# RG-LRU gate projections: neighbour half-tiles packed by on-chip DMA into one full-height operand

A Trainium2 kernel in raw Bass, reviewed for correctness before it was run.

## The reference

~~~python
import jax, jax.numpy as jnp
from jax import lax
import numpy as np
D_MODEL = 1024
BATCH = 1
SEQ = 512
DEPTH = 2
CHUNK = 64
LEFT_CHUNKS = 8
BAND = LEFT_CHUNKS + 1
N_HEADS = 16
HEAD_DIM = D_MODEL // N_HEADS
D_ATT = N_HEADS * HEAD_DIM
REL_CLIP = 128
N_REL = 2 * REL_CLIP + 1
D_RNN = ((4 * D_MODEL // 3 + 127) // 128) * 128
RNN_BLOCKS = 16
RNN_BLOCK_DIM = D_RNN // RNN_BLOCKS
CONV_WIDTH = 4
LRU_C = 8.0
D_FF = ((8 * D_MODEL // 3 + 127) // 128) * 128
EPS = 1e-6
IN_SPLITS = (D_RNN, 2 * D_RNN, 2 * D_RNN + D_ATT, 2 * D_RNN + 2 * D_ATT,
             2 * D_RNN + 3 * D_ATT, 2 * D_RNN + 3 * D_ATT + D_MODEL)
D_IN = 2 * D_RNN + 3 * D_ATT + 2 * D_MODEL
kernel_name = "hybrid_rglru_chunkattn_macaron"
def rms_norm(x, g):
    xf = x.astype(jnp.float32)
    ms = jnp.mean(xf * xf, axis=-1, keepdims=True)
    return (xf * lax.rsqrt(ms + EPS) * g.astype(jnp.float32)).astype(x.dtype)
def swiglu(h, w_gate, w_up, w_down):
    return (jax.nn.silu(h @ w_gate) * (h @ w_up)) @ w_down
def causal_depthwise_conv(x, w, b):
    S = x.shape[1]
    xp = jnp.pad(x, ((0, 0), (CONV_WIDTH - 1, 0), (0, 0)))
    out = b
    for j in range(CONV_WIDTH):
        out = out + xp[:, j:j + S] * w[j]
    return out
def block_diag_linear(x, w, b):
    B, S, _ = x.shape
    xb = x.reshape(B, S, RNN_BLOCKS, RNN_BLOCK_DIM)
    return jnp.einsum('bshi,hij->bshj', xb, w).reshape(B, S, D_RNN) + b
def rg_lru(x, w_a, b_a, w_x, b_x, lam):
    r = jax.nn.sigmoid(block_diag_linear(x, w_a, b_a).astype(jnp.float32))
    i = jax.nn.sigmoid(block_diag_linear(x, w_x, b_x).astype(jnp.float32))
    log_a = -LRU_C * r * jax.nn.softplus(-lam.astype(jnp.float32))
    a = jnp.exp(log_a)
    inp = jnp.sqrt(-jnp.expm1(2.0 * log_a)) * (i * x.astype(jnp.float32))
    def combine(left, right):
        a_l, b_l = left
        a_r, b_r = right
        return a_l * a_r, a_r * b_l + b_r
    _, h = lax.associative_scan(combine, (a, inp), axis=1)
    return h.astype(x.dtype)
def rel_bias_index():
    q_pos = np.arange(CHUNK)[:, None]
    k_pos = np.arange(BAND * CHUNK)[None, :] - LEFT_CHUNKS * CHUNK
    return np.clip(q_pos - k_pos, -REL_CLIP, REL_CLIP) + REL_CLIP
def chunked_attention(q, k, v, rel_table):
    B, S, H, Dh = q.shape
    N = S // CHUNK
    qc = q.reshape(B, N, CHUNK, H, Dh)
    pad = ((0, 0), (LEFT_CHUNKS, 0), (0, 0), (0, 0), (0, 0))
    kp = jnp.pad(k.reshape(B, N, CHUNK, H, Dh), pad)
    vp = jnp.pad(v.reshape(B, N, CHUNK, H, Dh), pad)
    band_idx = np.arange(N)[:, None] + np.arange(BAND)[None, :]
    kb = kp[:, band_idx].reshape(B, N, BAND * CHUNK, H, Dh)
    vb = vp[:, band_idx].reshape(B, N, BAND * CHUNK, H, Dh)
    valid = np.repeat(band_idx >= LEFT_CHUNKS, CHUNK, axis=1)
    bias = rel_table.astype(jnp.float32)[:, rel_bias_index()]
    s = jnp.einsum('bnqhd,bnkhd->bhnqk', qc, kb).astype(jnp.float32) * (HEAD_DIM ** -0.5)
    s = s + bias[None, :, None]
    s = jnp.where(valid[None, None, :, None, :], s, -1e30)
    p = jax.nn.softmax(s, axis=-1).astype(v.dtype)
    o = jnp.einsum('bhnqk,bnkhd->bnqhd', p, vb)
    return o.reshape(B, S, H * Dh)
def setup_inputs(seed: int = 0) -> dict:
    key = jax.random.key(seed)
    ks = jax.random.split(key, 32)
    nrm = lambda k, shape, scale: jax.random.normal(k, shape, jnp.float32) * scale
    gain = lambda k, shape: 1.0 + 0.02 * jax.random.normal(k, shape, jnp.float32)
    u = jax.random.uniform(ks[9], (DEPTH, D_RNN), jnp.float32, minval=0.9, maxval=0.999)
    a0 = u ** (1.0 / LRU_C)
    return {
        "x": nrm(ks[0], (BATCH, SEQ, D_MODEL), 1.0),
        "norm_ffn1": gain(ks[1], (DEPTH, D_MODEL)),
        "ffn1_w_gate": nrm(ks[2], (DEPTH, D_MODEL, D_FF), D_MODEL ** -0.5),
        "ffn1_w_up": nrm(ks[3], (DEPTH, D_MODEL, D_FF), D_MODEL ** -0.5),
        "ffn1_w_down": nrm(ks[4], (DEPTH, D_FF, D_MODEL), D_FF ** -0.5),
        "norm_mix": gain(ks[5], (DEPTH, D_MODEL)),
        "w_in": nrm(ks[6], (DEPTH, D_MODEL, D_IN), D_MODEL ** -0.5),
        "gate_bias": nrm(ks[7], (DEPTH, 2 * D_MODEL), 0.01),
        "conv_w": nrm(ks[8], (DEPTH, CONV_WIDTH, D_RNN), CONV_WIDTH ** -0.5),
        "conv_b": nrm(ks[10], (DEPTH, D_RNN), 0.01),
        "rg_w_a": nrm(ks[11], (DEPTH, RNN_BLOCKS, RNN_BLOCK_DIM, RNN_BLOCK_DIM), RNN_BLOCK_DIM ** -0.5),
        "rg_b_a": nrm(ks[12], (DEPTH, D_RNN), 0.01),
        "rg_w_x": nrm(ks[13], (DEPTH, RNN_BLOCKS, RNN_BLOCK_DIM, RNN_BLOCK_DIM), RNN_BLOCK_DIM ** -0.5),
        "rg_b_x": nrm(ks[14], (DEPTH, D_RNN), 0.01),
        "rg_lambda": jnp.log(a0) - jnp.log1p(-a0),
        "w_up_a": nrm(ks[15], (DEPTH, D_RNN, D_MODEL), D_RNN ** -0.5),
        "q_gain": gain(ks[16], (DEPTH, HEAD_DIM)),
        "k_gain": gain(ks[17], (DEPTH, HEAD_DIM)),
        "rel_table": nrm(ks[18], (DEPTH, N_HEADS, N_REL), 0.1),
        "w_up_b": nrm(ks[19], (DEPTH, D_ATT, D_MODEL), D_ATT ** -0.5),
        "w_out": nrm(ks[20], (DEPTH, D_MODEL, D_MODEL), D_MODEL ** -0.5),
        "norm_ffn2": gain(ks[21], (DEPTH, D_MODEL)),
        "ffn2_w_gate": nrm(ks[22], (DEPTH, D_MODEL, D_FF), D_MODEL ** -0.5),
        "ffn2_w_up": nrm(ks[23], (DEPTH, D_MODEL, D_FF), D_MODEL ** -0.5),
        "ffn2_w_down": nrm(ks[24], (DEPTH, D_FF, D_MODEL), D_FF ** -0.5),
    }
def reference(x, norm_ffn1, ffn1_w_gate, ffn1_w_up, ffn1_w_down, norm_mix, w_in, gate_bias,
              conv_w, conv_b, rg_w_a, rg_b_a, rg_w_x, rg_b_x, rg_lambda, w_up_a,
              q_gain, k_gain, rel_table, w_up_b, w_out,
              norm_ffn2, ffn2_w_gate, ffn2_w_up, ffn2_w_down):
    B, S, _ = x.shape
    for l in range(DEPTH):
        x = x + 0.5 * swiglu(rms_norm(x, norm_ffn1[l]), ffn1_w_gate[l], ffn1_w_up[l], ffn1_w_down[l])
        h = rms_norm(x, norm_mix[l])
        proj = h @ w_in[l]
        xr, yr, q, k, v, g_a, g_b = jnp.split(proj, IN_SPLITS, axis=-1)
        hr = rg_lru(causal_depthwise_conv(xr, conv_w[l], conv_b[l]),
                    rg_w_a[l], rg_b_a[l], rg_w_x[l], rg_b_x[l], rg_lambda[l])
        y_a = (jax.nn.gelu(yr) * hr) @ w_up_a[l]
        qh = rms_norm(q.reshape(B, S, N_HEADS, HEAD_DIM), q_gain[l])
        kh = rms_norm(k.reshape(B, S, N_HEADS, HEAD_DIM), k_gain[l])
        vh = v.reshape(B, S, N_HEADS, HEAD_DIM)
        y_b = chunked_attention(qh, kh, vh, rel_table[l]) @ w_up_b[l]
        gates = jnp.concatenate([g_a, g_b], axis=-1) + gate_bias[l]
        gate_a = jax.nn.sigmoid(gates[..., :D_MODEL])
        gate_b = jax.nn.sigmoid(gates[..., D_MODEL:])
        x = x + (gate_a * y_a + gate_b * y_b) @ w_out[l]
        x = x + 0.5 * swiglu(rms_norm(x, norm_ffn2[l]), ffn2_w_gate[l], ffn2_w_up[l], ffn2_w_down[l])
    return x
_drawn_inputs = setup_inputs
def setup_inputs(seed=0):
    import zlib
    import numpy as np
    out = dict(_drawn_inputs(seed))
    spreads = {}
    factors = {'norm_ffn1': 4.392,
     'norm_mix': 5.79,
     'gate_bias': 8.0,
     'rg_b_a': 23.293,
     'rg_b_x': 8.0,
     'q_gain': 8.0,
     'k_gain': 8.0,
     'rel_table': 7.362,
     'norm_ffn2': 4.984,
     'conv_b': 3.129}
    for name, (base, spread) in spreads.items():
        noise = np.random.default_rng([zlib.crc32(name.encode()), seed]).standard_normal(out[name].shape)
        drawn = base * np.exp(spread * noise) if base else spread * noise
        out[name] = __import__('jax').numpy.asarray(drawn.astype(out[name].dtype))
    for name, factor in factors.items():
        out[name] = (out[name] * factor).astype(out[name].dtype)
    return out
~~~

## The kernel before

This version passed the check below.

Parts that the change does not touch are left out, as marked.

~~~python
from contextlib import ExitStack
import numpy as np
import concourse.bass as bass
from concourse import mybir
F32, F32R = mybir.dt.float32, mybir.dt.float32r
ACT, ALU = mybir.ActivationFunctionType, mybir.AluOpType
P = 128
D, S, DEPTH = 1024, 512, 2
HEADS, HD, CHUNK = 16, 64, 64
REL_CLIP, CONV, LRU_C, EPS = 128, 4, 8.0, 1e-6
RNN = ((4 * D // 3 + P - 1) // P) * P
RB = RNN // 16
FF = ((8 * D // 3 + P - 1) // P) * P
KD, KR, KF, KS = D // P, RNN // P, FF // P, S // P
PAIR = 2 * P
TURNS = FF // PAIR
SLOTS, AHEAD = 4, 3
IDLE_TURNS = (16, 4)
CW = 4 * PAIR
XR0, YR0, Q0 = 0, RNN, 2 * RNN
K0, V0, G0 = Q0 + D, Q0 + 2 * D, Q0 + 3 * D
HALF = P // 2
def rg_blocks():
    blocks = []
    for m in range(KR):
        below, above = m * P % RB, -(m + 1) * P % RB
        if 0 < below <= HALF and 0 < above <= HALF:
            blocks += [(m, [(0, m, 0, P)]), (m, [(0, m - 1, HALF, P), (1, m + 1, 0, HALF)]),
                       (m, [(1, m, 0, P)]), (m, [(0, m + 1, 0, HALF), (1, m - 1, HALF, P)])]
        else:
            blocks += [(m, [(g, k, 0, P)]) for g in range(2) for k in (m - 1, m, m + 1) if 0 <= k < KR]
    return blocks
BLOCKS = rg_blocks()
BPC = CW // P - 1
RG_CHUNKS = -(-len(BLOCKS) // BPC)
def rg_at(m, g):
    return [n for n, (of, parts) in enumerate(BLOCKS) if of == m and any(p[0] == g for p in parts)]
G8 = [(0, 4), (4, 8)]
G22 = [(0, 4), (4, 8), (8, 12), (12, 16), (16, 20), (20, 22)]
G11A = [(0, 4), (4, 8), (8, 11)]
G11B = [(0, 3), (3, 6), (6, 9), (9, 11)]
UP_A = [G11A, G11A, G11B, G11B]
XR_CHUNKS = (KR // 2) * len(G8) + 1
FFN_CHUNKS = TURNS * 4 + (KD // 2) * len(G22)
MIX_CHUNKS = 2 * XR_CHUNKS + RG_CHUNKS + sum(map(len, UP_A)) + 2 * KD + 2 * KD + KD + KD + KD
CHUNKS = 2 * FFN_CHUNKS + MIX_CHUNKS
BEFORE_ATTENTION = FFN_CHUNKS + MIX_CHUNKS - 3 * KD
PAR, NPAR = {}, 0
for _name, _n in (("ffn1_next", KD), ("mix", KD), ("ffn2", KD), ("gate", 2 * KD), ("conv_w", CONV * KR),
# ... lines 50 to 52 left out
RELW = 2 * REL_CLIP + 1
RELPAD = 3 * P - 1
RELROW = 5 * P
SCRATCH = 2048
LINE = 512
SMALL_END = 200
TURNED = [(0, KS * P, (0,)), (KS * P, KS * P, (1, 3)), (2 * KS * P, 2 * P, (2,))]
LATE, EARLY = (2, 3), (1, 0)
ENDS = [(0, KD // 2), (KD // 2, KD - 2), (KD - 2, KD - 1), (KD - 1, KD)]
BANDS_HELD = 3
HALF_LN2 = 0.5 * float(np.log(2.0))
TINY = 1e-37
PER_TURN = {"hi_made": 4, "lo_made": 4, "chunk_begun": 4, "for_dve": 4, "silu_made": 2, "to_split": 2,
# ... lines 66 to 75 left out
class Counts:
# ... lines 77 to 90 left out
    def next(self, sem, by=1):
        self.step(sem, by)
        return self.now(sem)
    def enter(self, kind, table, reg, first=0):
        self.open[kind] = (table, first, {n: c.n for n, c in self.all.items()})
        for n, c in self.all.items():
# ... lines 97 to 106 left out
def trunk(nc, x_in, w_gate1, w_up1, w_down1, w_in, rg_band, w_up_a, w_up_b, w_out, w_gate2, w_up2, w_down2,
          params, rel_rev, first_gain, out):
    rel_rows = nc.dram_tensor("rel_rows", (DEPTH * HEADS, RELROW), F32)
    rel_band = nc.dram_tensor("rel_band", (DEPTH * HEADS, P, S), F32)
    ctx = ExitStack()
    with ctx:
        def sb(name, shape, dt=F32):
            return ctx.enter_context(nc.sbuf_tensor(name, shape, dt))
        def views(*parts):
            made = []
            with ExitStack() as scope:
                for n, (name, shape, dt) in enumerate(parts):
                    made.append(scope.enter_context(nc.sbuf_tensor(name, shape, dt)))
            return made
        def sem(name):
            return ctx.enter_context(nc.semaphore(name))
# ... lines 123 to 137 left out
        raw = sb("raw", [P, SLOTS, CW])
        whi, wlo = sb("whi", [P, SLOTS, CW], F32R), sb("wlo", [P, SLOTS, CW], F32R)
        tmp = sb("tmp", [P, 2, S])
        square = sb("square", [P, 2, S])
        rstd = square[:, 0, :]
        rstd_mix = sb("rstd_mix", [P, S])
        square_hi, square_lo = sb("square_hi", [P, 2, S], F32R), sb("square_lo", [P, 2, S], F32R)
        R = KR * S
        act_hi, act_lo, gate, _ = views(("act_hi", [P, KF, S], F32R), ("act_lo", [P, KF, S], F32R),
                                        ("gate", [P, 2, S], F32), ("pad_f", [P, 2048 - 8], F32))
        u, u_hi, u_lo, r = views(("u", [P, KR, S], F32), ("u_hi", [P, KR, S], F32R), ("u_lo", [P, KR, S], F32R),
                                 ("r", [P, KR, S], F32))
        _, scan, y = views(("pad_a", [P, R], F32), ("scan", [P, KR, S], F32), ("y", [P, KR, S], F32))
        ya_hi, _, ya_lo = views(("ya_hi", [P, KR, S], F32R), ("pad_b", [P, 2 * R], F32), ("ya_lo", [P, KR, S], F32R))
        TRI, N = P * (KS * (KS + 1) // 2), KD * S
        q, k, ya_out, gb_out, v, p0, p1, pt0, band2, pt1_tail = views(
            ("q", [P, KD, S], F32), ("k", [P, KD, S], F32), ("ya_out", [P, KD, S], F32), ("gb_out", [P, KD, S], F32),
            ("v", [P, KS, D], F32), ("p0", [P, TRI], F32), ("p1", [P, TRI], F32), ("pt0", [P, TRI], F32),
            ("band2", [P, S], F32), ("pt1_tail", [P, TRI - 2 * S], F32))
        o_hi, o_lo = views(("o_hi", [P, KD, S], F32R), ("o_lo", [P, KD, S], F32R))
        _, m_hi, m_lo = views(("pad_h", [P, 4 * N], F32), ("m_hi", [P, KD, S], F32R), ("m_lo", [P, KD, S], F32R))
        x_tok, _, rel_t = views(("x_tok", [P, KS, D], F32), ("pad_r", [P, 4 * N + KS * D + 3 * TRI - KS * D], F32),
                                ("rel_t", [DEPTH * HEADS, RELROW], F32))
        prob = [p0, p1]
        qk = [q, k]
        pt = [[pt0[:, at:at + width] for at, width, _ in TURNED],
              [square[:, 0, :], square[:, 1, :], pt1_tail[:, :]]]
        bias_of = [tmp[:, 0, :], tmp[:, 1, :], band2[:, :]]
        ps = ctx.enter_context(nc.psum_tensor("ps", [P, 8, S], F32))
        hi_made, lo_made, chunk_begun = sem("hi_made"), sem("lo_made"), sem("chunk_begun")
        raw_loaded = [sem(f"raw_loaded{s}") for s in range(SLOTS)]
        for_act, for_dve = sem("for_act"), sem("for_dve")
        bank_read = [sem(f"bank_read{b}") for b in range(8)]
        silu_made = sem("silu_made")
        square_made, square_used, rstd_made = sem("square_made"), sem("square_used"), sem("rstd_made")
        square_split = sem("square_split")
        norm_hi, norm_split = sem("norm_hi"), sem("norm_split")
        halves_done = sem("halves_done")
        to_split, split_hi, split_lo = sem("to_split"), sem("split_hi"), sem("split_lo")
        conv_begun, conv_step, gated, tanh_made = sem("conv_begun"), sem("conv_step"), sem("gated"), sem("tanh_made")
        logs_made, diff_made, drive_made = sem("logs_made"), sem("diff_made"), sem("drive_made")
        scan_step, soft_step = sem("scan_step"), sem("soft_step")
        lam_exp, decay_made = sem("lam_exp"), sem("decay_made")
        gelu_made, qk_made, qk_rstd = sem("gelu_made"), sem("qk_made"), sem("qk_rstd")
        scored, exp_made, inv_made = sem("scored"), sem("exp_made"), sem("inv_made")
        late_prob, early_prob = sem("late_prob"), sem("early_prob")
        turned, heads_out = [sem(f"turned{e}") for e in range(2)], sem("heads_out")
        gb_made, gb_act, ga_act = sem("gb_made"), sem("gb_act"), sem("ga_act")
        col_turned, xr_scaled = sem("col_turned"), sem("xr_scaled")
        band_masked = sem("band_masked")
        band_loaded = [sem(f"band_loaded{n}") for n in range(BANDS_HELD)]
        par_loaded = sem("par_loaded")
        counted = {
            "hi_made": hi_made, "lo_made": lo_made, "chunk_begun": chunk_begun, "for_act": for_act,
            "silu_made": silu_made, "for_dve": for_dve, "square_made": square_made, "square_used": square_used, "square_split": square_split, "norm_hi": norm_hi, "norm_split": norm_split,
             "halves_done": halves_done,
            "rstd_made": rstd_made,
            "to_split": to_split, "split_hi": split_hi, "split_lo": split_lo, "conv_begun": conv_begun,
            "conv_step": conv_step, "gated": gated, "tanh_made": tanh_made, "logs_made": logs_made,
            "diff_made": diff_made, "drive_made": drive_made, "scan_step": scan_step, "soft_step": soft_step,
            "lam_exp": lam_exp, "decay_made": decay_made, "gelu_made": gelu_made, "qk_made": qk_made,
            "qk_rstd": qk_rstd, "scored": scored, "exp_made": exp_made, "inv_made": inv_made,
            "late_prob": late_prob, "early_prob": early_prob, "heads_out": heads_out,
            "gb_made": gb_made, "gb_act": gb_act, "ga_act": ga_act, "col_turned": col_turned, "xr_scaled": xr_scaled,
            "band_masked": band_masked, "par_loaded": par_loaded,
            **{f"turned{e}": turned[e] for e in range(2)},
            **{f"bank_read{b}": bank_read[b] for b in range(8)},
            **{f"raw_loaded{s}": raw_loaded[s] for s in range(SLOTS)},
# ... lines 206 to 217 left out
        STARTS = {"lo_made": SLOTS}
# ... lines 219 to 222 left out
        XR_T, RG_T, YR_T, G_T, UA_T, QK_T = np.cumsum([0, KR, 2 * KR, KR, KD, KD]).tolist()
        V_BANKS = [4, 5, 2, 3, 6, 4, 5, 7]
        UB_T, OUT_T = 0, KD
        TURN_BANK, OUT_BANK, GB_BANK = ((4, 5), (1, 3), (4, 5)), 6, 7
# ... lines 227 to 232 left out
        def _(sp):
            C = counts(lo_made=0)
            place = [0]
            def load(src, shape):
                s = place[0] % SLOTS
                place[0] += 1
                sp.wait_ge(lo_made, C.next(lo_made))
                n = int(np.prod(shape))
                dst = raw[:, s, 0:n].rearrange("p (a b) -> p a b", a=shape[0]) if len(shape) == 2 else raw[:, s, 0:n]
                sp.dma_start(dst, src).then_inc(raw_loaded[s], 16)
            def rows(w, kt):
                return w.rearrange("l (k p) n -> p (l k) n", p=P)
            def pairs(w, kt, l, col, n_pairs, groups):
                v_ = rows(w, kt)
                for j in range(n_pairs):
                    for a, b in (groups[j] if isinstance(groups[0], list) else groups):
                        load(v_[:, bass.ds(l * kt + a, b - a), col + j * PAIR:col + (j + 1) * PAIR], (b - a, PAIR))
            def ffn(w_gate, w_up, w_down, l, behind_first=None):
                g_, u_ = rows(w_gate, KD), rows(w_up, KD)
                if behind_first:
                    for w in (g_, u_):
                        for a, b in G8:
                            load(w[:, bass.ds(l * KD + a, 4), 0:PAIR], (4, PAIR))
                            if w is g_ and a == 0:
                                behind_first()
                first = 1 if behind_first else 0
                with sp.Fori(first, TURNS) as i:
                    C.enter("turn", PER_TURN, i, first)
                    for w in (g_, u_):
                        for a, b in G8:
                            load(w[:, bass.ds(l * KD + a, 4), bass.ds(i * PAIR, PAIR)], (4, PAIR))
                    C.leave("turn", TURNS)
                pairs(w_down, KF, l, 0, KD // 2, G22)
            def x_in_tiles():
                x_t = x_in.rearrange("b (t p) d -> p (b t) d", p=P)
                for part in range(2):
                    at = slice(part * D // 2, (part + 1) * D // 2)
                    for n in range(KS):
                        sp.dma_start(x_tok[:, n, at], x_t[:, n, at]).then_inc(x_loaded[part * KS + n], 16)
            for l in range(DEPTH):
                final = l == DEPTH - 1
                if l:
                    sp.wait_ge(par_free, l)
                    sp.dma_start(par[:, :].rearrange("p (a n) -> p a n", a=1),
                                 params.rearrange("l p n -> p l n")[:, bass.ds(l, 1), :]).then_inc(par_loaded, 16)
                ffn(w_gate1, w_up1, w_down1, l, None if l else x_in_tiles)
                win = rows(w_in, KD)
                for base, band in ((XR0, False), (0, True), (YR0, False)):
                    if band:
                        bands = rg_band.rearrange("l p n -> p l n")
                        for c in range(RG_CHUNKS):
                            n = min(BPC, len(BLOCKS) - c * BPC) * P
                            load(bands[:, bass.ds(l, 1), c * BPC * P:c * BPC * P + n], (1, n))
                    else:
                        pairs(w_in, KD, l, base, KR // 2, G8)
                        load(win[:, bass.ds(l * KD, KD), base + (KR - 1) * P:base + KR * P], (KD, P))
                pairs(w_in, KD, l, G0, KD // 2, G8)
                pairs(w_up_a, KR, l, 0, KD // 2, UP_A)
                pairs(w_in, KD, l, Q0, KD, G8)
                sp.wait_ge(band_masked, C.next(band_masked))
                sp.wait_ge(rel_stored, 32)
                def band_of(head):
                    n = head % BANDS_HELD
                    rows_ = rel_band[:, :, :].rearrange("h p n -> p h n")[:, bass.ds(l * HEADS + head, 1), :]
# ... lines 297 to 305 left out
                for t in range(KD + 1):
# ... lines 307 to 310 left out
                    if t >= 2:
                        sp.wait_ge(exp_made, C.next(exp_made, 2 * KS))
                        for head in range(BANDS_HELD + 2 * (t - 2), min(BANDS_HELD + 2 * (t - 1), HEADS)):
                            band_of(head)
# ... lines 315 to 323 left out
            for c, (a, b) in enumerate(ENDS):
                for n in range(2):
                    sp.wait_ge(out_made[n], c + 1)
                    sp.dma_start(out_t[:, n * half:(n + 1) * half, a * P:b * P],
                                 y_tok[:, n * half:(n + 1) * half, a * P:b * P]).then_inc(out_stored, 16)
            sp.wait_ge(out_stored, 2 * len(ENDS) * 16)
        @block.gpsimd
        def _(pool):
            C = counts()
            nc.gpsimd.memset(soft[:, 0, :], 0.0).then_inc(lo_made, SLOTS)
            nc.gpsimd.memset(soft[:, 1, :], 0.0).then_inc(square_used, 2)
            nc.gpsimd.memset(ident[:, :], 0.0).then_inc(consts_made, 1)
            nc.gpsimd.memset(ones[:, :].bitcast(F32), 1.0).then_inc(chunk_begun, AHEAD)
            nc.gpsimd.memset(ones_head[:, :].bitcast(F32), 0.0).then_inc(consts_made, 1)
            pool.wait_ge(consts_made, 2)
# ... lines 339 to 343 left out
            pool.wait_ge(consts_made, 5)
            def lo(c, s):
                pool.wait_ge(hi_made, c + 1)
                nc.gpsimd.tensor_tensor(wlo[:, s, :], raw[:, s, :], whi[:, s, :].bitcast(F32), ALU.subtract
# ... lines 348 to 369 left out
        def _(act):
            C = counts()
            place = [0]
            def ring(n=1):
                for _ in range(n):
                    s = place[0] % SLOTS
                    place[0] += 1
                    act.wait_ge(chunk_begun, C.next(chunk_begun))
                    act.wait_ge(raw_loaded[s], C.next(raw_loaded[s], 16))
                    nc.scalar.activation(whi[:, s, :], raw[:, s, :], ACT.Copy).then_inc(hi_made, C.made(hi_made))
            def col(name, j=0):
                return par[:, PAR[name] + j:PAR[name] + j + 1]
            def read(b, dst, func, **how):
                act.wait_ge(for_act, C.next(for_act))
                nc.scalar.activation(dst, ps[:, b, :], func, **how).then_inc(bank_read[b], C.made(bank_read[b]))
            def hi_of(dst, src):
                act.wait_ge(to_split, C.next(to_split))
                nc.scalar.activation(dst, src, ACT.Copy).then_inc(split_hi, C.made(split_hi))
            def squared(t, src):
                act.wait_ge(square_used, C.next(square_used))
# ... lines 390 to 404 left out
            def high(t, src, gain):
                nc.scalar.activation(h_hi[:, t, :], src, ACT.Identity, scale=gain).then_inc(split_hi, C.made(split_hi))
            def renewed(t, b, gain):
                C.step(bank_read[b])
                act.wait_ge(bank_read[b], C.now(bank_read[b]))
                high(t, x[:, t, :], gain)
                squared(t, x[:, t, :])
            def ffn(gains, ends=False, first=None, behind=None, ahead=2):
                sum_high()
                ring(ahead)
# ... lines 415 to 646 left out
        def _(dve):
            C = counts(square_used=2)
            def col(name, j=0):
                return par[:, PAR[name] + j:PAR[name] + j + 1]
            def lo_of(dst, src, hi):
                dve.wait_ge(split_hi, C.next(split_hi))
                nc.vector.tensor_tensor(dst, src, hi.bitcast(F32), ALU.subtract).then_inc(split_lo, C.made(split_lo))
            def added(t):
                dve.wait_ge(square_made, C.next(square_made, 2 if t == 1 else 1))
                if t > 1:
                    dve.wait_ge(square_used, C.now(square_used))
                nc.vector.tensor_tensor(square[:, t % 2, :], square[:, t % 2, :], square[:, (t + 1) % 2, :], ALU.add
                                        ).then_inc(square_used, C.made(square_used))
            def low(t, src, gain):
                dve.wait_ge(split_hi, C.next(split_hi))
                nc.vector.scalar_tensor_tensor(h_lo[:, t, :], src, gain, h_hi[:, t, :].bitcast(F32), ALU.mult,
                                               ALU.subtract).then_inc(split_lo, C.made(split_lo))
            def summed(t):
                if t >= 2:
# ... lines 666 to 675 left out
            def renewed(t, gain):
# ... lines 677 to 680 left out
                summed(t)
            def ffn(gain, ends=False, behind=None):
                with dve.Fori(0, TURNS) as i:
                    C.enter("turn", PER_TURN, i)
# ... lines 685 to 688 left out
                    for m in range(2):
                        dve.wait_ge(split_lo, C.now(split_lo, 1 - m))
                        dve.wait_ge(for_dve, C.next(for_dve))
                        nc.vector.tensor_tensor(tmp[:, m, :], ps[:, 2 + m, :], rstd, ALU.mult
# ... lines 693 to 739 left out
            for l in range(DEPTH):
# ... lines 741 to 743 left out
                neg, z, c, e = (soft[:, n, :] for n in range(4))
                nc.vector.tensor_scalar(neg, lam, -1.0, None, ALU.mult).then_inc(soft_step, C.made(soft_step))
                dve.wait_ge(soft_step, C.now(soft_step))
                nc.vector.tensor_tensor(z, neg, lam, ALU.max).then_inc(soft_step, C.made(soft_step))
                C.step(bank_read[4])
                dve.wait_ge(rstd_made, C.next(rstd_made))
                def decays():
                    dve.wait_ge(lam_exp, C.next(lam_exp))
                    nc.vector.tensor_scalar(c, z, 2.0, None, ALU.add).then_inc(soft_step, C.made(soft_step))
                    dve.wait_ge(soft_step, C.now(soft_step))
                    nc.vector.reciprocal(c, c).then_inc(soft_step, C.made(soft_step))
# ... lines 755 to 758 left out
                    dve.wait_ge(soft_step, C.now(soft_step))
                    nc.vector.tensor_scalar(e, c, 1.0 / 17, None, ALU.mult).then_inc(soft_step, C.made(soft_step))
                    dve.wait_ge(soft_step, C.now(soft_step))
                    for n in range(15, 1, -2):
# ... lines 763 to 766 left out
                    dve.wait_ge(soft_step, C.now(soft_step))
                    nc.vector.tensor_scalar(neg, neg, 0.0, LRU_C, ALU.max, ALU.mult).then_inc(soft_step, C.made(soft_step))
                    dve.wait_ge(soft_step, C.now(soft_step))
                    nc.vector.scalar_tensor_tensor(decay[:, 0, :], e, 2 * LRU_C, neg, ALU.mult, ALU.add
# ... lines 771 to 799 left out
                            ins.then_inc(bank_read[b], C.made(bank_read[b]))
                for t in range(0, KR, 2):
                    both = range(t, min(t + 2, KR))
                    for n in both:
                        xr_out(mix_bank(XR_T + n))
                    dve.wait_ge(xr_scaled, C.now(xr_scaled))
                    if t == 2:
                        dve.wait_ge(col_turned, C.next(col_turned))
                        nc.vector.tensor_copy(rstd_col[:, :], ps[:, 1, 0:S:P]).then_inc(bank_read[1], C.made(bank_read[1]))
                    for n in both:
                        conv(n)
                    for n in both:
                        lo_of(u_lo[:, n, :], u[:, n, :], u_hi[:, n, :])
                for m in range(KR):
                    C.step(bank_read[mix_bank(RG_T + 2 * m)])
                    C.step(bank_read[mix_bank(RG_T + 2 * m + 1)])
                    dve.wait_ge(bank_read[mix_bank(RG_T + 2 * m + 1)], C.now(bank_read[mix_bank(RG_T + 2 * m + 1)]))
                    nc.vector.tensor_tensor(u[:, m, :], u[:, m, :], gate[:, m % 2, :], ALU.mult
                                            ).then_inc(gated, C.made(gated))
                def yr_out(t):
                    scaled(y[:, t, :], mix_bank(YR_T + t))
                def ga_out(t):
                    scaled(ya_out[:, t, :], mix_bank(G_T + t))
                for m in range(KR + 3):
                    if m in (3, 7, 11):
# ... lines 825 to 847 left out
                for t in range(KR):
# ... lines 849 to 857 left out
                    if t + 2 < KR:
                        dve.wait_ge(split_lo, C.now(split_lo))
                        gated_h(t + 2)
                dve.wait_ge(split_lo, C.now(split_lo))
                nc.vector.memset(bias_of[0][0:CHUNK, S - CHUNK:S], -1e30)
                nc.vector.memset(bias_of[1][0:CHUNK, S - CHUNK:S], -1e30)
# ... lines 864 to 894 left out
                qk_scaled(2 * KD - 1)
                def biased(t, blocks):
                    if blocks is LATE:
                        for head in (2 * t, 2 * t + 1):
                            n = head % BANDS_HELD
                            dve.wait_ge(band_loaded[n], C.next(band_loaded[n], 32))
                    for i in blocks:
                        for e in range(2):
# ... lines 903 to 912 left out
                            nc.vector.tensor_tensor_reduce(prob[e][:, tri(i):tri(i + 1)], ps[:, b, part],
                                                           bias_of[(2 * t + e) % BANDS_HELD][:, S - (i + 1) * P:S], -1.0,
                                                           3e38, ALU.add, ALU.min, mx[:, e, i:i + 1]
                                                           ).then_inc(bank_read[b], C.made(bank_read[b]))
                def inverted(blocks):
                    at = slice(min(blocks), max(blocks) + 1)
                    dve.wait_ge(exp_made, C.next(exp_made, 2 * len(blocks)))
                    nc.vector.reciprocal(inv[:, :, at], total[:, :, at]).then_inc(inv_made, C.made(inv_made))
                def normalised(blocks, ready):
                    dve.wait_ge(inv_made, C.now(inv_made))
                    for i in blocks:
# ... lines 924 to 943 left out
                for t in range(KD):
# ... lines 945 to 955 left out
                    if t + 1 < KD:
                        inverted(EARLY)
                        normalised(EARLY, early_prob)
                    dve.wait_ge(split_hi, C.next(split_hi))
                    nc.vector.tensor_tensor(o_lo[:, t, :], ps[:, OUT_BANK, :], o_hi[:, t, :].bitcast(F32), ALU.subtract
                                            ).then_inc(bank_read[OUT_BANK], C.made(bank_read[OUT_BANK]))
# ... lines 962 to 972 left out
                for t in range(KD):
                    lo_of(m_lo[:, t, :], tmp[:, t % 2, :], m_hi[:, t, :])
                    if t + 2 < KD:
                        dve.wait_ge(split_lo, C.now(split_lo))
                        merged(t + 2)
                for t in range(KD):
# ... lines 979 to 990 left out
        def _(pe):
            C = counts(square_used=2)
            place = [0]
            begun = [True]
            def chunk():
# ... lines 996 to 999 left out
                return s
            def product(b, w_hi, w_lo, x_hi, x_lo, start, stop):
                ins = pe.matmul(ps[:, b, :], w_hi, x_lo, start=start, stop=False)
                if not begun[0]:
                    ins.then_inc(chunk_begun, C.made(chunk_begun))
                    begun[0] = True
                pe.matmul(ps[:, b, :], w_hi, x_hi, start=False, stop=False)
                return pe.matmul(ps[:, b, :], w_lo, x_hi, start=False, stop=stop)
            def columns(s, at, m):
                return whi[:, s, at + m * P:at + (m + 1) * P], wlo[:, s, at + m * P:at + (m + 1) * P]
            def pair(groups, kt, banks, hi, lo, ready, wait, behind=None):
                for g, (a, z) in enumerate(groups):
                    s = chunk()
                    for m, b in enumerate(banks):
                        if g == 0:
                            pe.wait_ge(bank_read[b], C.now(bank_read[b]))
                        for kk in range(a, z):
                            if wait and m == 0:
                                pe.wait_ge(split_lo, C.next(split_lo))
                            ins = product(b, *columns(s, (kk - a) * PAIR, m), hi[:, kk, :], lo[:, kk, :],
                                          kk == 0, kk == kt - 1)
# ... lines 1021 to 1023 left out
                    if behind:
                        behind(g)
            def single(b, hi, lo, ready):
                s = chunk()
                pe.wait_ge(bank_read[b], C.now(bank_read[b]))
# ... lines 1029 to 1079 left out
            def x_turned(part):
                for n in range(KS):
                    pe.wait_ge(x_loaded[part * KS + n], 16)
                    for t in range(part * KD // 2, (part + 1) * KD // 2):
                        ins = pe.transpose(ps[:, t, n * P:(n + 1) * P], x_tok[:, n, t * P:(t + 1) * P], ident[:, :])
                        if n == KS - 1:
                            ins.then_inc(for_act, C.made(for_act))
                            C.step(bank_read[t])
                    if not part and n < KS - 1:
# ... lines 1089 to 1091 left out
            for l in range(DEPTH):
# ... lines 1093 to 1099 left out
                        pe.wait_ge(rstd_made, C.next(rstd_made))
                        pe.wait_ge(bank_read[1], C.now(bank_read[1]))
                        for n in range(KS):
                            at = slice(n * P, (n + 1) * P)
                            ins = pe.transpose(ps[:, 1, at], rstd_mix[:, at], ident[:, :])
                        ins.then_inc(col_turned, C.made(col_turned))
                        C.step(bank_read[1])
                for t in range(0, KR - 1, 2):
                    pair(G8, KD, (mix_bank(XR_T + t), mix_bank(XR_T + t + 1)), h_hi, h_lo, for_dve, t == 0,
                         {0: norm_behind, 2: columns_turned}.get(t))
                single(mix_bank(XR_T + KR - 1), h_hi, h_lo, for_dve)
                seen = 0
                for n, (m, parts) in enumerate(BLOCKS):
                    if n % BPC == 0:
                        s = chunk()
                    while seen <= max(kk for _, kk, _, _ in parts):
                        pe.wait_ge(split_lo, C.next(split_lo))
                        seen += 1
                    for g, _, _, _ in parts:
                        b = mix_bank(RG_T + 2 * m + g)
                        if n == rg_at(m, g)[0]:
                            pe.wait_ge(bank_read[b], C.now(bank_read[b]))
                    if len(parts) == 2:
                        pe.wait_ge(halves_done, C.now(halves_done))
                    at = slice(n % BPC * P, (n % BPC + 1) * P)
                    for i, (w, u_) in enumerate(((whi, u_lo), (whi, u_hi), (wlo, u_hi))):
                        for g, kk, r0, r1 in parts:
                            b = mix_bank(RG_T + 2 * m + g)
                            done = i == 2 and n == rg_at(m, g)[-1]
                            ins = pe.matmul(ps[:, b, :], w[r0:r1, s, at], u_[r0:r1, kk, :],
                                            start=i == 0 and n == rg_at(m, g)[0], stop=done)
                            if not begun[0]:
                                ins.then_inc(chunk_begun, C.made(chunk_begun))
                                begun[0] = True
                            if done:
                                ins.then_inc(for_act, C.made(for_act))
                                C.step(bank_read[b])
                            elif i == 2 and len(parts) == 2:
                                ins.then_inc(halves_done, C.made(halves_done))
                for t in range(0, KR - 1, 2):
                    pair(G8, KD, (mix_bank(YR_T + t), mix_bank(YR_T + t + 1)), h_hi, h_lo, for_dve, False)
                single(mix_bank(YR_T + KR - 1), h_hi, h_lo, for_dve)
                for t in range(0, KD, 2):
                    pair(G8, KD, (mix_bank(G_T + t), mix_bank(G_T + t + 1)), h_hi, h_lo, for_dve, False)
                for t in range(0, KD, 2):
                    pair(UP_A[t // 2], KR, (mix_bank(UA_T + t), mix_bank(UA_T + t + 1)), ya_hi, ya_lo, for_dve,
                         t == 0)
                def head_sums(t):
                    for n in (t, t + 1):
                        C.step(square_made)
                        pe.wait_ge(square_split, C.next(square_split))
# ... lines 1151 to 1155 left out
                for t in range(0, 2 * KD, 2):
                    pair(G8, KD, (mix_bank(QK_T + t), mix_bank(QK_T + t + 1)), h_hi, h_lo, for_dve, False)
                    if t:
                        head_sums(t - 2)
                def scores(t, blocks):
                    for i in blocks:
                        for e in range(2):
# ... lines 1163 to 1165 left out
                        for e in range(2):
                            b, part = score_at(t, e, i)
                            head = slice(e * HD, (e + 1) * HD)
                            pe.matmul(ps[:, b, part], q[head, t, i * P:(i + 1) * P], k[head, t, 0:(i + 1) * P],
                                      start=True, stop=True).then_inc(scored, C.made(scored))
                    for i in blocks:
                        for e in range(2):
                            C.step(bank_read[score_at(t, e, i)[0]])
                for half in range(2):
                    for a in range(0, KD, 2):
                        s = chunk()
                        for t in range(KS):
# ... lines 1178 to 1180 left out
                            for kk in (a, a + 1):
# ... lines 1182 to 1185 left out
                                if not begun[0]:
                                    ins.then_inc(chunk_begun, C.made(chunk_begun))
                                    begun[0] = True
                                pe.matmul(ps[:, b, :], h_hi[:, kk, tok], w, start=False, stop=False)
# ... lines 1190 to 1236 left out
                for t in range(KD):
                    gb_slot = chunk()
                    pe.wait_ge(late_prob, C.next(late_prob, 2 * len(LATE)))
                    pe.wait_ge(early_prob, C.next(early_prob, 2 * len(EARLY)))
                    turn(0)
                    turn(1)
# ... lines 1243 to 1272 left out
def kernel(**inputs):
    import concourse.bacc as bacc
    from concourse.bass_utils import run_bass_kernel_spmd as run
    a = {n: np.ascontiguousarray(v) for n, v in inputs.items()}
    def tiles(v):
        return v.reshape(DEPTH, -1, P).transpose(0, 2, 1)
    conv = a["conv_w"].reshape(DEPTH, CONV * RNN)
    params = np.concatenate(
        [tiles(v) for v in (np.roll(a["norm_ffn1"], -1, axis=0), a["norm_mix"], a["norm_ffn2"], a["gate_bias"])]
        + [tiles(conv)]
        + [tiles(a[n]) for n in ("conv_b", "rg_b_a", "rg_b_x", "rg_lambda")]
        + [np.concatenate([a[n], a[n]], axis=1)[:, :, None] for n in ("q_gain", "k_gain")], axis=2)
    band = np.zeros((DEPTH, P, len(BLOCKS) * P), np.float32)
    for n, (m, g, kk) in [(n, (m, g, kk)) for n, (m, parts) in enumerate(BLOCKS) for g, kk, _, _ in parts]:
        for blk in range(RNN // RB):
            r0, r1 = max(blk * RB, kk * P), min((blk + 1) * RB, (kk + 1) * P)
            c0, c1 = max(blk * RB, m * P), min((blk + 1) * RB, (m + 1) * P)
            if r0 < r1 and c0 < c1:
                w = a["rg_w_x" if g else "rg_w_a"]
                band[:, r0 - kk * P:r1 - kk * P, n * P + c0 - m * P:n * P + c1 - m * P] = \
                    w[:, blk, r0 - blk * RB:r1 - blk * RB, c0 - blk * RB:c1 - blk * RB]
    rel = a["rel_table"][:, :, ::-1].reshape(DEPTH * HEADS, RELW)
    arrays = {
        "x": a["x"], "w_gate1": a["ffn1_w_gate"], "w_up1": a["ffn1_w_up"], "w_down1": a["ffn1_w_down"],
        "w_in": a["w_in"], "rg_band": band, "w_up_a": a["w_up_a"], "w_up_b": a["w_up_b"], "w_out": a["w_out"],
        "w_gate2": a["ffn2_w_gate"], "w_up2": a["ffn2_w_up"], "w_down2": a["ffn2_w_down"], "params": params,
        "rel_rev": rel, "first_gain": tiles(a["norm_ffn1"])[0],
    }
    arrays = {f"in_{n}": np.ascontiguousarray(v) for n, v in arrays.items()}
    nc = bacc.Bacc("TRN2", target_bir_lowering=False, num_devices=1, dynamic_dma_scratch_size=SCRATCH)
    args = [nc.dram_tensor(n, v.shape, mybir.dt.from_np(v.dtype), kind="ExternalInput").ap()
            for n, v in arrays.items()]
    args.append(nc.dram_tensor("out", (1, S, D), F32, kind="ExternalOutput").ap())
# ... lines 1306 to 1308 left out
~~~

## The change

For the odd gate tiles, whose 88-wide blocks reach at most 64 rows into each neighbour, the kernel used to issue two half-height matmuls per neighbour block. This version has SP copy the lower half of tile m-1 and the upper half of tile m+1, high and low parts together, into a 128-row `packed` buffer. One ordinary three-pass `product` then covers both neighbours for a gate. The band weights are laid out to match, two packed slots rotate, and `u_split` and `pack_loaded` replace `halves_done`.

~~~diff
--- before.py
+++ after.py
@@ -19,23 +19,20 @@
 CW = 4 * PAIR
 XR0, YR0, Q0 = 0, RNN, 2 * RNN
 K0, V0, G0 = Q0 + D, Q0 + 2 * D, Q0 + 3 * D
 HALF = P // 2
+def neighbours(m):
+    return m * P % RB, -(m + 1) * P % RB
+PACKED = [m for m in range(KR) if all(0 < n <= HALF for n in neighbours(m))]
+PACKS_HELD = 2
 def rg_blocks():
-    blocks = []
-    for m in range(KR):
-        below, above = m * P % RB, -(m + 1) * P % RB
-        if 0 < below <= HALF and 0 < above <= HALF:
-            blocks += [(m, [(0, m, 0, P)]), (m, [(0, m - 1, HALF, P), (1, m + 1, 0, HALF)]),
-                       (m, [(1, m, 0, P)]), (m, [(0, m + 1, 0, HALF), (1, m - 1, HALF, P)])]
-        else:
-            blocks += [(m, [(g, k, 0, P)]) for g in range(2) for k in (m - 1, m, m + 1) if 0 <= k < KR]
-    return blocks
+    return [(m, g, k) for m in range(KR) for g in range(2)
+            for k in ((m, None) if m in PACKED else [k for k in (m - 1, m, m + 1) if 0 <= k < KR])]
 BLOCKS = rg_blocks()
 BPC = CW // P - 1
 RG_CHUNKS = -(-len(BLOCKS) // BPC)
 def rg_at(m, g):
-    return [n for n, (of, parts) in enumerate(BLOCKS) if of == m and any(p[0] == g for p in parts)]
+    return [n for n, block in enumerate(BLOCKS) if block[:2] == (m, g)]
 G8 = [(0, 4), (4, 8)]
 G22 = [(0, 4), (4, 8), (8, 12), (12, 16), (16, 20), (20, 22)]
 G11A = [(0, 4), (4, 8), (8, 11)]
 G11B = [(0, 3), (3, 6), (6, 9), (9, 11)]
@@ -146,8 +143,10 @@
         act_hi, act_lo, gate, _ = views(("act_hi", [P, KF, S], F32R), ("act_lo", [P, KF, S], F32R),
                                         ("gate", [P, 2, S], F32), ("pad_f", [P, 2048 - 8], F32))
         u, u_hi, u_lo, r = views(("u", [P, KR, S], F32), ("u_hi", [P, KR, S], F32R), ("u_lo", [P, KR, S], F32R),
                                  ("r", [P, KR, S], F32))
+        _, u_parts, _, packed = views(("pad_u", [P, R], F32), ("u_parts", [P, 2, KR, S], F32R), ("pad_g", [P, R + 2 * S], F32),
+                                      ("packed", [P, PACKS_HELD, 2, S], F32R))
         _, scan, y = views(("pad_a", [P, R], F32), ("scan", [P, KR, S], F32), ("y", [P, KR, S], F32))
         ya_hi, _, ya_lo = views(("ya_hi", [P, KR, S], F32R), ("pad_b", [P, 2 * R], F32), ("ya_lo", [P, KR, S], F32R))
         TRI, N = P * (KS * (KS + 1) // 2), KD * S
         q, k, ya_out, gb_out, v, p0, p1, pt0, band2, pt1_tail = views(
@@ -171,9 +170,10 @@
         silu_made = sem("silu_made")
         square_made, square_used, rstd_made = sem("square_made"), sem("square_used"), sem("rstd_made")
         square_split = sem("square_split")
         norm_hi, norm_split = sem("norm_hi"), sem("norm_split")
-        halves_done = sem("halves_done")
+        u_split = sem("u_split")
+        pack_loaded = [sem(f"pack_loaded{n}") for n in range(PACKS_HELD)]
         to_split, split_hi, split_lo = sem("to_split"), sem("split_hi"), sem("split_lo")
         conv_begun, conv_step, gated, tanh_made = sem("conv_begun"), sem("conv_step"), sem("gated"), sem("tanh_made")
         logs_made, diff_made, drive_made = sem("logs_made"), sem("diff_made"), sem("drive_made")
         scan_step, soft_step = sem("scan_step"), sem("soft_step")
@@ -189,9 +189,9 @@
         par_loaded = sem("par_loaded")
         counted = {
             "hi_made": hi_made, "lo_made": lo_made, "chunk_begun": chunk_begun, "for_act": for_act,
             "silu_made": silu_made, "for_dve": for_dve, "square_made": square_made, "square_used": square_used, "square_split": square_split, "norm_hi": norm_hi, "norm_split": norm_split,
-             "halves_done": halves_done,
+             "u_split": u_split,
             "rstd_made": rstd_made,
             "to_split": to_split, "split_hi": split_hi, "split_lo": split_lo, "conv_begun": conv_begun,
             "conv_step": conv_step, "gated": gated, "tanh_made": tanh_made, "logs_made": logs_made,
             "diff_made": diff_made, "drive_made": drive_made, "scan_step": scan_step, "soft_step": soft_step,
@@ -262,8 +262,16 @@
                         for a, b in G8:
                             load(w[:, bass.ds(l * KD + a, 4), bass.ds(i * PAIR, PAIR)], (4, PAIR))
                     C.leave("turn", TURNS)
                 pairs(w_down, KF, l, 0, KD // 2, G22)
+            def pack(l, i, m):
+                at = l * len(PACKED) + i
+                sp.wait_ge(u_split, l * KR + m + 2)
+                if i >= PACKS_HELD:
+                    sp.wait_ge(for_act, KD + l * 2 * KR + 2 * (PACKED[i - PACKS_HELD] + 1))
+                for to, k in ((0, m - 1), (HALF, m + 1)):
+                    sp.dma_start(packed[to:to + HALF, at % PACKS_HELD, :, :].bitcast(F32), u_parts[HALF - to:P - to, :, k, :].bitcast(F32)
+                                 ).then_inc(pack_loaded[at % PACKS_HELD], 16)
             def x_in_tiles():
                 x_t = x_in.rearrange("b (t p) d -> p (b t) d", p=P)
                 for part in range(2):
                     at = slice(part * D // 2, (part + 1) * D // 2)
@@ -280,8 +288,11 @@
                 for base, band in ((XR0, False), (0, True), (YR0, False)):
                     if band:
                         bands = rg_band.rearrange("l p n -> p l n")
                         for c in range(RG_CHUNKS):
+                            for i, m in enumerate(PACKED):
+                                if c == (2, 2, 5, 6, 7)[i]:
+                                    pack(l, i, m)
                             n = min(BPC, len(BLOCKS) - c * BPC) * P
                             load(bands[:, bass.ds(l, 1), c * BPC * P:c * BPC * P + n], (1, n))
                     else:
                         pairs(w_in, KD, l, base, KR // 2, G8)
@@ -808,9 +819,11 @@
                         nc.vector.tensor_copy(rstd_col[:, :], ps[:, 1, 0:S:P]).then_inc(bank_read[1], C.made(bank_read[1]))
                     for n in both:
                         conv(n)
                     for n in both:
-                        lo_of(u_lo[:, n, :], u[:, n, :], u_hi[:, n, :])
+                        dve.wait_ge(split_hi, C.next(split_hi))
+                        nc.vector.tensor_tensor(u_lo[:, n, :], u[:, n, :], u_hi[:, n, :].bitcast(F32), ALU.subtract
+                                                ).then_inc(u_split, C.made(u_split))
                 for m in range(KR):
                     C.step(bank_read[mix_bank(RG_T + 2 * m)])
                     C.step(bank_read[mix_bank(RG_T + 2 * m + 1)])
                     dve.wait_ge(bank_read[mix_bank(RG_T + 2 * m + 1)], C.now(bank_read[mix_bank(RG_T + 2 * m + 1)]))
@@ -1108,35 +1121,28 @@
                     pair(G8, KD, (mix_bank(XR_T + t), mix_bank(XR_T + t + 1)), h_hi, h_lo, for_dve, t == 0,
                          {0: norm_behind, 2: columns_turned}.get(t))
                 single(mix_bank(XR_T + KR - 1), h_hi, h_lo, for_dve)
                 seen = 0
-                for n, (m, parts) in enumerate(BLOCKS):
+                for n, (m, g, kk) in enumerate(BLOCKS):
                     if n % BPC == 0:
                         s = chunk()
-                    while seen <= max(kk for _, kk, _, _ in parts):
-                        pe.wait_ge(split_lo, C.next(split_lo))
+                    while seen <= (m if kk is None else kk):
+                        pe.wait_ge(u_split, C.next(u_split))
                         seen += 1
-                    for g, _, _, _ in parts:
-                        b = mix_bank(RG_T + 2 * m + g)
-                        if n == rg_at(m, g)[0]:
-                            pe.wait_ge(bank_read[b], C.now(bank_read[b]))
-                    if len(parts) == 2:
-                        pe.wait_ge(halves_done, C.now(halves_done))
-                    at = slice(n % BPC * P, (n % BPC + 1) * P)
-                    for i, (w, u_) in enumerate(((whi, u_lo), (whi, u_hi), (wlo, u_hi))):
-                        for g, kk, r0, r1 in parts:
-                            b = mix_bank(RG_T + 2 * m + g)
-                            done = i == 2 and n == rg_at(m, g)[-1]
-                            ins = pe.matmul(ps[:, b, :], w[r0:r1, s, at], u_[r0:r1, kk, :],
-                                            start=i == 0 and n == rg_at(m, g)[0], stop=done)
-                            if not begun[0]:
-                                ins.then_inc(chunk_begun, C.made(chunk_begun))
-                                begun[0] = True
-                            if done:
-                                ins.then_inc(for_act, C.made(for_act))
-                                C.step(bank_read[b])
-                            elif i == 2 and len(parts) == 2:
-                                ins.then_inc(halves_done, C.made(halves_done))
+                    b = mix_bank(RG_T + 2 * m + g)
+                    first, last = n == rg_at(m, g)[0], n == rg_at(m, g)[-1]
+                    if first:
+                        pe.wait_ge(bank_read[b], C.now(bank_read[b]))
+                    if kk is None:
+                        at = l * len(PACKED) + PACKED.index(m)
+                        pe.wait_ge(pack_loaded[at % PACKS_HELD], (at // PACKS_HELD + 1) * 32)
+                        x_hi, x_lo = packed[:, at % PACKS_HELD, 0, :], packed[:, at % PACKS_HELD, 1, :]
+                    else:
+                        x_hi, x_lo = u_hi[:, kk, :], u_lo[:, kk, :]
+                    ins = product(b, *columns(s, n % BPC * P, 0), x_hi, x_lo, first, last)
+                    if last:
+                        ins.then_inc(for_act, C.made(for_act))
+                        C.step(bank_read[b])
                 for t in range(0, KR - 1, 2):
                     pair(G8, KD, (mix_bank(YR_T + t), mix_bank(YR_T + t + 1)), h_hi, h_lo, for_dve, False)
                 single(mix_bank(YR_T + KR - 1), h_hi, h_lo, for_dve)
                 for t in range(0, KD, 2):
@@ -1282,15 +1288,17 @@
         + [tiles(conv)]
         + [tiles(a[n]) for n in ("conv_b", "rg_b_a", "rg_b_x", "rg_lambda")]
         + [np.concatenate([a[n], a[n]], axis=1)[:, :, None] for n in ("q_gain", "k_gain")], axis=2)
     band = np.zeros((DEPTH, P, len(BLOCKS) * P), np.float32)
-    for n, (m, g, kk) in [(n, (m, g, kk)) for n, (m, parts) in enumerate(BLOCKS) for g, kk, _, _ in parts]:
+    for n, m, g, kk, to, lo, hi in [
+            (n, m, g, k, to, lo, hi) for n, (m, g, kk) in enumerate(BLOCKS)
+            for k, to, lo, hi in ([(kk, 0, 0, P)] if kk is not None else [(m - 1, 0, HALF, P), (m + 1, HALF, 0, HALF)])]:
         for blk in range(RNN // RB):
-            r0, r1 = max(blk * RB, kk * P), min((blk + 1) * RB, (kk + 1) * P)
+            r0, r1 = max(blk * RB, kk * P + lo), min((blk + 1) * RB, kk * P + hi)
             c0, c1 = max(blk * RB, m * P), min((blk + 1) * RB, (m + 1) * P)
             if r0 < r1 and c0 < c1:
                 w = a["rg_w_x" if g else "rg_w_a"]
-                band[:, r0 - kk * P:r1 - kk * P, n * P + c0 - m * P:n * P + c1 - m * P] = \
+                band[:, to + r0 - kk * P - lo:to + r1 - kk * P - lo, n * P + c0 - m * P:n * P + c1 - m * P] = \
                     w[:, blk, r0 - blk * RB:r1 - blk * RB, c0 - blk * RB:c1 - blk * RB]
     rel = a["rel_table"][:, :, ::-1].reshape(DEPTH * HEADS, RELW)
     arrays = {
         "x": a["x"], "w_gate1": a["ffn1_w_gate"], "w_up1": a["ffn1_w_up"], "w_down1": a["ffn1_w_down"],
~~~

## The check

The check is the build for the chip, then a run in the instruction-level simulator with its race detector on. The run must end, and the outputs must be finite and agree with the reference within bounds. The ways it can end:

A. it passes
B. a data race: two accesses to the same memory (SBUF, PSUM or DRAM) that nothing orders, a PSUM bank conflict among them
C. a semaphore race: a wait that different increments can meet, or an increment or clear that is not ordered with a wait and can change what the wait sees
D. deadlock or hang: instructions wait on each other for ever, whether the build finds the cycle, the simulator stops, or the run times out
E. NaN or inf turns up in an output or on the way
F. wrong values: finite, but they differ from the reference by more than the check allows
G. a read of memory that was never written or still holds another tile's data, or an access out of bounds
H. the build refuses the kernel: no space, an operand or instruction that the hardware rules do not allow, or a check of the builder such as low-precision accumulation
I. the chip stops the program with an error

## The review, before the run

**Geometry.** RNN=1408, RB=88, KR=11. `neighbours` gives (40,8), (32,16), (24,24), (16,32), (8,40) for m=1,3,5,7,9, so `PACKED` has five entries, matching `(2, 2, 5, 6, 7)`. There are 52 blocks in 8 chunks of 7, as before. Packed row i is row 64+i of tile m-1, and packed row 64+i is row i of tile m+1. The host's `to + r0 - kk * P - lo` places weights the same way. All 128 rows are written, so nothing uninitialised is read.

**Accumulation.** Each (m, g) starts on its first block and stops on its last. `for_act` still rises gate 0 then gate 1, 22 per layer. `product` also raises `chunk_begun` on the first matmul of a chunk. Safe.

**Aliases (fp32 offsets).** `u_hi` is [5632,11264) and `u_lo` is [11264,16896), so `u_parts` covers exactly the two. `gate` ends at 23552, where `packed` begins; it ends at 25600.

**DMA reads of u.** SP waits `u_split` ≥ 11l+m+2, so tiles through m+1 are split. DVE waited on `split_hi` first, which covers ACT's writes. `scan` and `y` later overwrite these bytes. The overwrites follow the RG matmuls, and those waited on `pack_loaded`. Ordered.

**Packed slots.** Each pack adds 2×16. PE waits for 32, 64, 96, 128 and 160 per slot, which matches `(at // PACKS_HELD + 1) * 32` over both layers. Reuse within a layer waits for both gates of the tile two packs back. In layer 1, i=0 and i=1 have no explicit guard. Their `u_split` wait follows layer 1's XR products, which follow every layer 0 RG matmul in PE order.

**`for_act` total.** The base KD matches the eight increments in `x_turned`, and RG gives 2·KR per layer. This holds only if the hidden PE code (V, output) adds none. The visible pair and single calls use `for_dve`.

**Deadlock.** ACT's ring for chunk c needs PE to have begun chunk c-3.
- Pack m=5, before band chunk 5, needs tile 1 done (n≤7); chunk 2 begins at n=14.
- Pack m=7, before chunk 6, needs tile 3 done (n≤17); chunk 3 begins at n=21.
- Pack m=9, before chunk 7, needs tile 5 done (n≤27); chunk 4 begins at n=28.

So these `for_act` waits cannot hold up a ring that is otherwise ready. The two packs before chunk 2 need `u_split` ≥ 5. ACT must therefore make `u_hi[4]` before ringing the thirteenth mix chunk after chunk 0, which is likely but hidden. PE first consumes the packs at chunks 0, 2, 3, 5 and 6. SP can reach each one with only earlier `lo_made` counts.

**`split_lo`.** DVE makes 11 fewer per layer and PE takes 11 fewer. An ACT-side count hidden from view would break this; none is visible.

**Dtype.** Both DMA sides are bitcast to F32. The Trainium skill's DMA page says a float32r destination counts as a cast, which only the GpSimd queue may do; the bitcast avoids that. `ones` is already an F32R tensor written through an F32 view, but by a memset and not by a DMA.

**Least trust: the tail of the views.**
- The old high-water mark was `pad_f`, ending at 25592. `packed` ends 8 elements (32 bytes) higher. The odd size `2048 - 8` hints at a tight limit. The known buffers plus the views come to about 216.5 KiB. Against 224 KiB less the 2 KiB scratch, that leaves a few KiB for hidden tensors.
- `rel_t` occupies [24320,24960) on 32 partitions, inside `packed`. SP waits `rel_stored` only after the packs. Ordering must come from whichever engine waits between the row store and the band build, early in layer 0, and reaches SP through ACT, PE and DVE. This is plausible but not visible.

Chances: A 60, B 10, C 2, D 7, E 1, F 3, G 3, H 13, I 1.

Forecast: A.

## The result

The version read memory that it had not written, or went out of bounds.

~~~text
RuntimeError: Attempt to read data for sbuf tensor u_parts (id: 43) accessed memory that's potentially conflicting with
  - u_hi (line 116, 
~~~

## The repair

A later version passed the same check. Against the failing version:

~~~diff
--- before.py
+++ after.py
@@ -136,22 +136,21 @@
         whi, wlo = sb("whi", [P, SLOTS, CW], F32R), sb("wlo", [P, SLOTS, CW], F32R)
         tmp = sb("tmp", [P, 2, S])
         square = sb("square", [P, 2, S])
         rstd = square[:, 0, :]
         rstd_mix = sb("rstd_mix", [P, S])
         square_hi, square_lo = sb("square_hi", [P, 2, S], F32R), sb("square_lo", [P, 2, S], F32R)
         R = KR * S
         act_hi, act_lo, gate, _ = views(("act_hi", [P, KF, S], F32R), ("act_lo", [P, KF, S], F32R),
                                         ("gate", [P, 2, S], F32), ("pad_f", [P, 2048 - 8], F32))
-        u, u_hi, u_lo, r = views(("u", [P, KR, S], F32), ("u_hi", [P, KR, S], F32R), ("u_lo", [P, KR, S], F32R),
-                                 ("r", [P, KR, S], F32))
-        _, u_parts, _, packed = views(("pad_u", [P, R], F32), ("u_parts", [P, 2, KR, S], F32R), ("pad_g", [P, R + 2 * S], F32),
-                                      ("packed", [P, PACKS_HELD, 2, S], F32R))
+        u, u_parts, r, _, packed = views(("u", [P, KR, S], F32), ("u_parts", [P, 2, KR, S], F32R), ("r", [P, KR, S], F32),
+                                         ("pad_p", [P, 2 * S], F32), ("packed", [P, PACKS_HELD, 2, S], F32R))
+        u_hi, u_lo = u_parts[:, 0, :, :], u_parts[:, 1, :, :]
         _, scan, y = views(("pad_a", [P, R], F32), ("scan", [P, KR, S], F32), ("y", [P, KR, S], F32))
         ya_hi, _, ya_lo = views(("ya_hi", [P, KR, S], F32R), ("pad_b", [P, 2 * R], F32), ("ya_lo", [P, KR, S], F32R))
         TRI, N = P * (KS * (KS + 1) // 2), KD * S
         q, k, ya_out, gb_out, v, p0, p1, pt0, band2, pt1_tail = views(
             ("q", [P, KD, S], F32), ("k", [P, KD, S], F32), ("ya_out", [P, KD, S], F32), ("gb_out", [P, KD, S], F32),
             ("v", [P, KS, D], F32), ("p0", [P, TRI], F32), ("p1", [P, TRI], F32), ("pt0", [P, TRI], F32),
             ("band2", [P, S], F32), ("pt1_tail", [P, TRI - 2 * S], F32))
         o_hi, o_lo = views(("o_hi", [P, KD, S], F32R), ("o_lo", [P, KD, S], F32R))
         _, m_hi, m_lo = views(("pad_h", [P, 4 * N], F32), ("m_hi", [P, KD, S], F32R), ("m_lo", [P, KD, S], F32R))
~~~

## Why

**The fault.** Two declarations name the same bytes, and the data goes in under one name and out under the other.

`views` enters its tensors in a local `with ExitStack() as scope:` and leaves it, so the next `views` call places its tensors from the same start. Two of the failing version's `views` calls matter here:

- `u, u_hi, u_lo, r = views(...)` puts `u_hi` at fp32 offsets [5632, 11264) and `u_lo` at [11264, 16896), since R = 11 · 512 = 5632.
- `_, u_parts, _, packed = views(("pad_u", [P, R], F32), ("u_parts", [P, 2, KR, S], F32R), ...` puts `u_parts` at [5632, 16896), exactly the two together.

The printed DVE code writes the low part as `u_lo[:, n, :]` and reads the high part as `u_hi[:, n, :]`. No printed instruction writes through `u_parts`. Apart from its declaration, it occurs only as the DMA source in `pack`: `u_parts[HALF - to:P - to, :, k, :].bitcast(F32)`.

**The order of events.** For l = 0, SP reaches `pack(l, 0, 1)` before it loads band chunk 2. It waits for `u_split` to reach 0·11 + 1 + 2 = 3, so tiles 0 to 2 have been split. The first DMA in code order then reads rows 64 to 127 of tile 0, both parts.

The bytes are written and the wait is right, but the simulator counts those of the high part as belonging to `u_hi`. The read comes through `u_parts`, and it stops with "Attempt to read data for sbuf tensor u_parts (id: 43) accessed memory that's potentially conflicting with" and names `u_hi`. This is the refusal of a read of bytes that still belong to another tensor, which is case G.

**The repair.** Two changes remove the fault together. `u_parts` becomes the allocated tensor in the same `views` call as `u` and `r`, and `u_hi, u_lo = u_parts[:, 0, :, :], u_parts[:, 1, :, :]` makes the old names slices of it. Writer and reader now go through one tensor. The uses of `u_hi[:, kk, :]` and `u_lo[:, kk, :]` elsewhere need no edit.

The rest of the hunk keeps the layout. `r` stays at 3R, where it was. The old padding `pad_g` of R + 2S becomes `r` plus `pad_p` of 2S, so `packed` still begins at 4R + 2S = 23552 and ends at 25600. None of this bears on the refusal.

No address, semaphore, wait or instruction changes in the printed diff. The repair therefore alters only the tensor through which the bytes are named. It does not loosen the check: the simulator can now see that the DMA reads what ACT and DVE wrote. The repaired version passed with the race detector on, so the packing scheme, its waits and its slot reuse pass that check as they stood.

**Not settled.** The message is cut after `u_hi (line 116, `. Whether `u_lo` was listed as well, and which `pack` DMA was stopped, is not shown. The first one in code order is the likely one.

## On a chip

Only the checker objects, as far as the evidence goes: by the `views` offsets `u_parts` covers `u_hi` and `u_lo` byte for byte, and the repair leaves every address and wait unchanged. Page "SBUF — State Buffer" of the Trainium skill describes a compute operand as a start address with steps and counts, with no tensor name in it, and the DMA too would have read the split values; neither version's run on a chip is shown (not run).

## The review in hindsight

The step that went wrong is under "Aliases": "`u_hi` is [5632,11264) and `u_lo` is [11264,16896), so `u_parts` covers exactly the two." The arithmetic is right, and the repair keeps those addresses. The review took matching addresses as proof that the read was good and moved on to ordering. It did not ask under which tensor the bytes had been written.

The change itself showed the answer. `u_parts` stands in two places, its declaration in a separate `views` call and the DMA source in `pack`. It is never a destination in the printed code, so every read through it had to fetch bytes put there under another name. That is the simulator's ownership refusal, yet G got 3 per cent.

Under "Geometry" the review closed the uninitialised-read question for the destination: "All 128 rows are written, so nothing uninitialised is read." For the DMA's source it checked, under "DMA reads of u", that the split comes before the read, but not through which tensor the split was written.

Least trust went to "the tail of the views", for space and for `rel_t` lying under `packed`. Neither was the fault: the repaired version keeps `packed` at the same end and passes. The review's checks of slot counts and chunk order fit that pass as well.

## What to carry to other kernels

When a change lays a second tensor over bytes that another tensor fills, list for each name who writes and who reads through it. Here the simulator refused a read through a separately allocated tensor whose bytes had been written through another, even though the addresses matched and the waits were right. To see one region both whole and in parts, allocate the whole once and take the parts as slices of it, as the repair does with `u_hi` and `u_lo`.
